# A change to a kernel

A Trainium2 kernel in raw Bass. Each change is traced through the code before it is run; then its result is given, and at the end why.

## The inputs

From the reference program:

~~~python
D_MODEL = 1024
BATCH = 1
SEQ = 256
DEPTH = 2
D_FF = 2816
N_EVEN = (DEPTH + 1) // 2
N_ODD = DEPTH // 2
N_ADA = 9
EPS = 1e-6
NEG_INF = -1e30
Q_BLOCK = 128
CONV_WIDTH = 512
CONV_GROUPS = 8
CONV_TAPS = 3
MLA_HEADS = 8
MLA_NOPE = 64
MLA_ROPE = 32
MLA_V = 64
Q_LORA = 256
KV_LORA = 128
ROPE_THETA = 10000.0
HY_IN = 3 * CONV_WIDTH + Q_LORA + KV_LORA + MLA_ROPE
HY_MIX = CONV_WIDTH + MLA_HEADS * MLA_V
NSA_HEADS = 16
NSA_KV_HEADS = 2
NSA_GROUP = NSA_HEADS // NSA_KV_HEADS
NSA_DK = 64
CMP_BLOCK = 32
CMP_STRIDE = 16
CMP_HID = 128
SLC_BLOCK = 64
N_SEL = 8
WINDOW = 512
FORCE_SCORE = 1e4
NSA_KV_W = 2 * NSA_KV_HEADS * NSA_DK
NSA_IN = NSA_HEADS * NSA_DK + 3 * NSA_KV_W + 3 * NSA_HEADS
N_MIXERS = 2
CONV_WIDTH_2 = 31
N_HEADS = 8
HEAD_DIM = 64
QK_WIDTH = N_HEADS * 2 * HEAD_DIM
V_WIDTH = N_HEADS * 2 * HEAD_DIM
RMS_EPS = 1e-6
SUBLN_EPS = 1e-5
LN_EPS = 1e-5
N_CONV_LAYERS = (DEPTH + 1) // 2
N_ATTN_LAYERS = DEPTH // 2
_drawn_inputs = setup_inputs
def setup_inputs(seed=0):
    out = dict(first_inputs(seed))
    for name, value in second_inputs(seed + 1).items():
        if name != "x":
            out[name + "_2"] = value
    return out
def setup_inputs(seed=0):
    import zlib
    import numpy as np
    out = dict(_drawn_inputs(seed))
    spreads = {}
    factors = {'norm_g': 3.615,
     'hy_q_norm': 8.0,
     'hy_kv_norm': 8.0,
     'nsa_cmp_pe': 21.264,
     'nsa_gate_b': 23.262,
     'attn_lambda_q1_2': 6.694,
     'attn_lambda_q2_2': 3.944,
     'conv_b_pw1_2': 2.667,
     'conv_ln_b_2': 2.809}
    for name, (base, spread) in spreads.items():
        noise = np.random.default_rng([zlib.crc32(name.encode()), seed]).standard_normal(out[name].shape)
        drawn = base * np.exp(spread * noise) if base else spread * noise
        out[name] = __import__('jax').numpy.asarray(drawn.astype(out[name].dtype))
    for name, factor in factors.items():
        out[name] = (out[name] * factor).astype(out[name].dtype)
    return out
~~~

## The kernel

This version passes the check below. Parts that the changes do not touch are left out, as marked.

~~~python
import math
from contextlib import ExitStack
from itertools import groupby
import numpy as np
import concourse.bass as bass
from concourse import mybir
F32 = mybir.dt.float32
F32R = mybir.dt.float32r
BF16 = mybir.dt.bfloat16
I32 = mybir.dt.int32
ALU = mybir.AluOpType
ACT = mybir.ActivationFunctionType
AXX = mybir.AxisListType.X
P = 128
T = 256
TT = T // P
D = 1024
KD = D // P
# ... lines 19 to 21 left out
SLAB = 2048
EPS = 1e-6
# ... lines 24 to 31 left out
def inv_freq():
    half = 16
# ... lines 34 to 36 left out
    at = 0
# ... lines 38 to 66 left out
    def take(self, name, n=1):
        v = self.get(name, 0)
        self[name] = v + n
        return v
def program(nc, x_in, pos_in, vec_in, con_in, ada_in, stream_in, out):
    ctx = ExitStack()
    with ctx:
        def sb(name, shape, dt=F32):
            return ctx.enter_context(nc.sbuf_tensor(name, shape, dt))
        def ps(name, shape):
            return ctx.enter_context(nc.psum_tensor(name, shape, F32))
        def sem(name):
            return ctx.enter_context(nc.semaphore(name))
        raw = [sb(f"raw{s}", [P, SLAB]) for s in range(3)]
        hi = [sb(f"hi{s}", [P, SLAB], F32R) for s in range(3)]
        lo = [sb(f"lo{s}", [P, SLAB], F32R) for s in range(3)]
# ... lines 83 to 85 left out
        hf = sb("hf", [P, KD, T])
        h_hi = sb("h_hi", [P, KD, T], F32R)
        h_lo = sb("h_lo", [P, KD, T], F32R)
        silu = sb("silu", [P, 2 * T])
        gf = sb("gf", [P, 2 * T])
        g_hi = sb("g_hi", [P, 2 * T], F32R)
        g_lo = sb("g_lo", [P, 2 * T], F32R)
        z_hi = sb("z_hi", [P, 2 * T], F32R)
        z_lo = sb("z_lo", [P, 2 * T], F32R)
# ... lines 95 to 100 stand in the diff
        mod = sb("mod", [P, 2 * NADA * KD])
        gain = sb("gain", [P, KD])
        gate = sb("gate", [P, KD])
        gate_bias = sb("gate_bias", [P, KD])
        eps_ = sb("eps", [P, 2])
        ln_eps = sb("ln_eps", [P, 1])
        ident = sb("ident", [P, P])
# ... lines 108 to 121 left out
        kT = sb("kT", [P, KD, T])
# ... lines 123 to 133 left out
        Y = ps("Y", [P, KD, T])
        AB = ps("AB", [P, 2, 512])
        M = ps("M", [P, 512])
        N = ps("N", [P, 512])
# ... lines 138 to 143 left out
        lo_done = [sem(f"lo_done{s}") for s in range(3)]
        used = [sem(f"used{s}") for s in range(3)]
# ... lines 146 to 155 left out
        x_new = sem("x_new")
        sq_ready = sem("sq_ready")
        pair_ready = sem("pair_ready")
        y_ready = sem("y_ready")
        stat_ready = sem("stat_ready")
# ... lines 161 to 167 stand in the diff
        silu_done = sem("silu_done")
        gf_done = sem("gf_done")
        ghi_done = sem("ghi_done")
        glo_done = sem("glo_done")
# ... lines 172 to 191 left out
        p_ready = sem("p_ready")
        t_ready = sem("t_ready")
        pt_ready = sem("pt_ready")
        pv_done = sem("pv_done")
# ... lines 196 to 202 stand in the diff
        maps_ready = sem("maps_ready")
        head_var = sem("head_var")
        head_root = sem("head_root")
        nsa_ot = sem("nsa_ot")
# ... lines 207 to 233 left out
        def mm3(out_, w_hi, w_lo, r_hi, r_lo, start, stop, **kw):
            nc.tensor.matmul(out_, w_hi, r_hi, start=start, stop=False, **kw)
            nc.tensor.matmul(out_, w_hi, r_lo, start=False, stop=False, **kw)
            return nc.tensor.matmul(out_, w_lo, r_hi, start=False, stop=stop, **kw)
        block = ctx.enter_context(nc.Block())
        plan = [("begin",)]
        for n in range(6):
            layer, j = divmod(n, 3)
            plan.append(("norm", n))
            plan.append([("ffn", 2 * layer + j // 2), ("hybrid",) if layer == 0 else ("nsa",)][j == 1])
            plan.append(("add", n))
        plan.append(("final",))
        for n in range(6):
            layer, j = divmod(n, 3)
            plan.append(("norm", 6 + n))
            plan.append([("ffn", 4 + 2 * layer + j // 2), ("conformer",) if layer == 0 else ("diff",)][j == 1])
            plan.append(("add", 6 + n))
        plan.append(("end",))
        NSLAB = sum({"ffn": 3 * NSTEP, "hybrid": 14, "nsa": 16, "conformer": 12, "diff": 16}.get(kind, 0)
# ... lines 253 to 270 stand in the diff
        BANKS = ((0, 1), (2, 3), (4, 5), (6, 7))
        def tail_first(kind, n=6):
            return n % 3 != 1 if kind == "add" else kind == "final" or 0 < n < 6 and n % 3 != 2
        def place(kind, n=6):
            ks = [k for part in (TAIL if tail_first(kind, n) else BANKS) for k in part]
            return {k: i for i, k in enumerate(ks)}
# ... lines 277 to 372 left out
        def pre_gain(n):
            l, j = divmod(n - 6, 3)
            return v("mix_pre", l * KD, KD) if j == 1 else v("ffn_pre", (2 * l + j // 2) * KD, KD)
# ... lines 376 to 381 stand in the diff
        ab_tok = by_token(AB[:, :, :])
        def tok(t_):
            return t_[:, :].rearrange("p (t n) -> p t n", t=TT)
        def result_bank(eng, c, n, b):
            last = c["slab"] - c["ahead"] - 1
            if n % 3 == 1:
                j = last - 3 + b
                eng.wait_ge(used[j % 3], j // 3 + 1)
            elif b < len(TAIL) - 1:
                eng.wait_ge(y_ready, 4 * (n // 3 * 2 + n % 3 // 2) + b + 1)
            else:
                eng.wait_ge(used[last % 3], last // 3 + 1)
        @block.sync
        def _(sp):
            c = Count()
            def load(slot, slab, n):
                if not isinstance(n, int) or n:
                    sp.wait_ge(lo_done[slot], n)
                sp.dma_start(raw[slot][:, :], stream_in[bass.ds(slab, 1), :, :].rearrange("a p n -> (a p) n")
                             ).then_inc(raw_in[slot], 16)
# ... lines 402 to 404 left out
            def load_unit(slot, first, part, n):
                if not isinstance(n, int) or n:
                    sp.wait_ge(lo_done[slot], n)
                sp.dma_start(raw[slot][:, :].rearrange("p (s n) -> p s n", s=2),
                             stream_in[bass.ds(first, 2), :, part * SLAB // 2:(part + 1) * SLAB // 2].rearrange(
                                 "s p n -> p s n")).then_inc(raw_in[slot], 16)
# ... lines 411 to 418 left out
            def begin():
# ... lines 420 to 425 left out
                sp.dma_start(hf[:, :, :].rearrange("p k t -> p (k t)")[:, 0:NCON], con_in).then_inc(con_loaded, 16)
# ... lines 427 to 429 left out
                for n in range(2):
                    half = slice(n * SLAB, (n + 1) * SLAB)
                    sp.dma_start(ada_raw[:, 0, half], ada_in[3, :, half]).then_inc(ada_late[n], 16)
# ... lines 433 to 473 left out
            def end():
                for k in range(0, KD, 2):
                    sp.wait_ge(x_new, c["x_new"] - KD + k + 2)
# ... lines 477 to 485 left out
        def _(pe):
            c = Count()
            def slab():
                j = c.take("slab")
                pe.wait_ge(lo_done[j % 3], j // 3 + 1)
# ... lines 491 to 496 left out
            def keep_warm(n):
                for _ in range(n):
                    nc.tensor.matmul(AB[:, 1, :], zero_b[:, 0:P], zero_b[:, :], start=True, stop=True)
            def begin():
# ... lines 501 to 526 left out
                for j in range(PAIR):
                    for k in range(KD // 2):
                        nc.tensor.matmul(first_bank(3)[:, j * WIDE:(j + 1) * WIDE], w[k][:, j * P:(j + 1) * P],
                                         cact[:, k:k + 1].to_broadcast([P, WIDE]), start=(j == 0 and k == 0), stop=False,
                                         skip_group_check=True)
                spread()
                pe.wait_ge(ada_part, KD // 2)
                for j in range(PAIR):
                    mm = nc.tensor.matmul(first_bank(3)[:, j * WIDE:(j + 1) * WIDE], ada_acc[:, j * P:(j + 1) * P],
                                          one[:, 0:1].to_broadcast([P, WIDE]), start=False, stop=True,
                                          skip_group_check=True)
                mm.then_inc(ada_first, 1)
            def sums(parts, ones_):
                for i, (done, n, sq) in enumerate(parts):
                    pe.wait_ge(done, n)
                    for t in range(TT):
                        mm = nc.tensor.matmul(M[:, t * WIDE:(t + 1) * WIDE], sq[:, t * P:(t + 1) * P], ones_[:, 0:WIDE],
                                              start=(i == 0 and t == 0), stop=(i == len(parts) - 1),
                                              skip_group_check=True)
# ... lines 546 to 560 left out
            def tree_sums(sq, kind, n=6):
                s0, p0, at = c.take("sq", KD), c.take("pair", 3), place(kind, n)
                parts = [(sq_ready, s0 + at[k] + 1, sq[:, k, :]) for k in (4, 5, 6, 7)]
# ... lines 564 to 567 left out
            def stat_tree(sq, kind, n=6):
                tree_sums(sq, kind, n)
                spread(fill=(4, 5))
            def norm(n):
# ... lines 572 to 577 stand in the diff
                        pe.wait_ge(ada_mod, ADA_MIX[1] + 1)
                    stat_tree(hf, "norm", n)
                c.take("h", KD)
            def wait_h(k):
                pe.wait_ge(h_ready, c["h"] - KD + k + 1)
            def unit(slot):
                return [w[slot][:, :].rearrange("p (s k n) -> p k s n", s=2, k=KD // 2) for w in (hi, lo)]
            def mm3_tok(out_, k, t, w_hi, w_lo, start, stop):
                at = slice(t * P, (t + 1) * P)
                nc.tensor.matmul(out_, h_hi[:, k, at], w_hi, start=start, stop=False)
                nc.tensor.matmul(out_, h_hi[:, k, at], w_lo, start=False, stop=False)
                return nc.tensor.matmul(out_, h_lo[:, k, at], w_hi, start=False, stop=stop)
            def up(slot, part):
                w_hi, w_lo = unit(slot)
# ... lines 592 to 595 left out
                mm.then_inc(used[slot], 1)
            def first_up():
                c.take("half")
                js = [c.take("slab") for _ in range(2)]
                for part, j in enumerate(js):
                    pe.wait_ge(lo_done[j % 3], j // 3 + 1)
                    w_hi, w_lo = unit(j % 3)
                    for kk in range(KD // 2):
                        k = part * KD // 2 + kk
                        if k:
                            wait_h(k)
                            for t in range(TT):
                                mm = mm3_tok(y_tok[:, t], k, t, w_hi[:, kk], w_lo[:, kk], False, k == KD - 1)
                            continue
                        pe.wait_ge(hh_ready, c["h"] - KD + 1)
                        for t in range(TT):
                            for w in (w_hi, w_lo):
                                nc.tensor.matmul(y_tok[:, t], h_hi[:, 0, t * P:(t + 1) * P], w[:, 0], start=w is w_hi,
                                                 stop=False)
                        wait_h(0)
                        for t in range(TT):
                            nc.tensor.matmul(y_tok[:, t], h_lo[:, 0, t * P:(t + 1) * P], w_hi[:, 0], start=False,
                                             stop=False)
                    mm.then_inc(used[j % 3], 1)
# ... lines 620 to 626 left out
            def by_chunk(banks):
                js = [c.take("slab") for _ in banks]
                half = c.take("half") + 1
                pe.wait_ge(hh_ready, c["h"] - KD + 1)
                for i, (j, bank) in enumerate(zip(js, banks)):
                    s_ = j % 3
                    pe.wait_ge(*((lo_half, half) if i else (lo_done[s_], j // 3 + 1)))
# ... lines 634 to 638 left out
                for j, bank in zip(js, banks):
                    for cc in range(2):
                        nc.tensor.matmul(bank[:, cc * T:(cc + 1) * T], hi[j % 3][:, cc * P:(cc + 1) * P], h_lo[:, 0, :],
                                         start=False, stop=False, skip_group_check=True)
                for k in range(1, KD):
                    wait_h(k)
                    for i, (j, bank) in enumerate(zip(js, banks)):
                        s_ = j % 3
                        if i == 1 and k == KD // 2:
                            pe.wait_ge(lo_done[s_], j // 3 + 1)
                        for cc in range(2):
                            at = k * 2 * P + cc * P
                            mm = mm3(bank[:, cc * T:(cc + 1) * T], hi[s_][:, at:at + P], lo[s_][:, at:at + P],
                                     h_hi[:, k, :], h_lo[:, k, :], False, k == KD - 1,
# ... lines 653 to 668 stand in the diff
                                 t_hi[:, cc * T:(cc + 1) * T], t_lo[:, cc * T:(cc + 1) * T],
                                 first and n % 2 == 0 and cc == 0, False, skip_group_check=True)
# ... lines 671 to 680 stand in the diff
                ring = step_slots(c.take("slab", 3 * NSTEP - 3))
                def step(i, ada, first=False, last=False):
                    pe.wait_ge(lo_done[ring[0][0]], i + (ring[0][1] + 1))
                    up(ring[0][0], 0)
                    if first:
                        turn_gated(i + g0)
                    pe.wait_ge(lo_done[ring[1][0]], i + (ring[1][1] + 1))
                    up(ring[1][0], 1)
                    pe.wait_ge(lo_done[ring[2][0]], i + (ring[2][1] + 1))
# ... lines 690 to 694 left out
                    down(ring[2][0], first=first, between=behind if last else None)
                    if not last:
                        behind()
                step(1, n_ada > 0, first=True)
# ... lines 699 to 701 left out
                        step(i, ada)
                step(NSTEP - 1, NSTEP - 1 <= n_ada, last=True)
                j = c.take("slab")
                pe.wait_ge(lo_done[j % 3], j // 3 + 1)
# ... lines 706 to 711 stand in the diff
                stat_tree(hf, "final")
            READERS = {"a": read_act, "d": read_dve, "c": cu_done, "y": yc_done, "h": hid_ready, "m": cmp_copied,
                       "g": gate_in, "e": lam_exp}
            def result(*readers):
# ... lines 716 to 722 left out
            def halves(bank):
# ... lines 724 to 727 left out
            def features(outs, paced=False):
                w_hi, w_lo, done = slab()
# ... lines 730 to 737 left out
            def tokens(outs, n, between=None):
                w_hi, w_lo, done = slab()
# ... lines 740 to 751 left out
            def out_product_of(h0):
                parts_of = {}
                def part(j, chunks):
                    if chunks[0] == 0:
                        parts_of[j] = slab()
                    w_hi, w_lo, done = parts_of[j]
                    for k in chunks:
                        pe.wait_ge(h_ready, h0 + k + 1)
# ... lines 760 to 766 left out
            def turn(n_chunks):
                for m in range(n_chunks // 2):
                    bank = result((h_ready, c["h"] + KD - n_chunks + 2 * m + 2))
# ... lines 770 to 776 left out
            def attention(groups, lead, lag, beside=None):
                g0 = c.take("grp", len(groups))
                b0 = c.take("batch", groups[-1]["batch"] + 1)
                def scores(g):
# ... lines 781 to 787 left out
                    if "mask" in gr:
                        bank = score_bank(g, lead)
                        w = gr["room"] if not gr.get("flat") else 2 * gr["room"]
                        for u, (q_ap, k_ap) in enumerate(gr["units"]):
                            nc.tensor.matmul(bank[:, u * w:(u + 1) * w], q_ap, k_ap, start=(u == 0), stop=False,
                                             skip_group_check=True)
# ... lines 794 to 796 left out
                        nc.tensor.matmul(out_, l_ap, r_ap.unsqueeze(1).to_broadcast([P, n, r]), start=False, stop=True,
                                         skip_group_check=True).then_inc(s_ready, 1)
# ... lines 799 to 966 left out
            def nsa():
# ... lines 968 to 1062 left out
                part = out_product_of(c["h"])
# ... lines 1064 to 1074 left out
            def conformer():
# ... lines 1076 to 1097 left out
            def diff():
# ... lines 1099 to 1105 left out
                bank = result("e")
# ... lines 1107 to 1109 left out
                def feature_half(cc):
                    if cc == 0:
                        held["slab"], held["outs"] = slab(), halves(result("d"))
                    w_hi, w_lo, done = held["slab"]
# ... lines 1114 to 1119 left out
                def token_half(t):
                    if t == 0:
                        held["slab"], held["outs"] = slab(), halves(result("a"))
                    w_hi, w_lo, done = held["slab"]
# ... lines 1124 to 1129 left out
                def turn_pair(pair):
                    pe.wait_ge(ot_ready, pair + 1)
                    bank = result((h_ready, c["h"] + 2 * pair + 2))
# ... lines 1133 to 1155 left out
                part = out_product_of(c["h"])
# ... lines 1157 to 1172 left out
        def _(pool):
            c = Count()
            def tree(sq, kind, n=6):
                s0, p0, at = c.take("sq", KD), c.take("pair", 3), place(kind, n)
                pool.wait_ge(sq_ready, s0 + at[1] + 1)
                nc.gpsimd.tensor_tensor(sq[:, 0, :], sq[:, 0, :], sq[:, 1, :], ALU.add).then_inc(pair_ready, 1)
                pool.wait_ge(sq_ready, s0 + at[3] + 1)
                nc.gpsimd.tensor_tensor(sq[:, 2, :], sq[:, 2, :], sq[:, 3, :], ALU.add).then_inc(pair_ready, 1)
                pool.wait_ge(pair_ready, p0 + 2)
                nc.gpsimd.tensor_tensor(sq[:, 0, :], sq[:, 0, :], sq[:, 2, :], ALU.add).then_inc(pair_ready, 1)
            for kind, *a in plan:
                if kind == "conformer" or kind == "norm" and a[0] >= 6:
# ... lines 1185 to 1191 stand in the diff
                if kind == "ffn" and a[0] == 5:
                    pool.wait_ge(x_new, X_BEFORE[8])
                    nc.gpsimd.memset(kz[0:64, :, 1, :], 0.0).then_inc(kz_zeroed, 1)
                    nc.gpsimd.memset(kz[64:128, :, 0, :], 0.0).then_inc(kz_zeroed, 1)
                    pool.wait_ge(kz_zeroed, 2)
        @block.scalar
        def _(act):
            c = Count()
            def link(ins):
                act_n = c.take("link") + 1
                ins.then_inc(act_link, 1)
                act.wait_ge(act_link, act_n)
            def split(slot, n):
                if not isinstance(n, int) or n:
                    act.wait_ge(used[slot], n)
                act.wait_ge(raw_in[slot], n * 16 + 16)
                nc.scalar.activation(hi[slot][:, :], raw[slot][:, :], ACT.Copy).then_inc(hi_done[slot], 1)
# ... lines 1209 to 1214 left out
            def ahead(n=2):
# ... lines 1216 to 1229 left out
            def deviation(eps=eps_):
                act.wait_ge(stat_ready, c.take("stat") + 1)
                nc.scalar.activation(root[:, :], M[:, 0:TT * WIDE:WIDE], ACT.Abs_reciprocal_sqrt, bias=eps[:, 0:1]).then_inc(sqrt_ready, 1)
            def sqrt_table():
                nc.scalar.activation(eps_[:, 1:2], eps_[:, 0:1], ACT.Abs_reciprocal_sqrt)
            def squares(kind, n=6):
                for k, i in place(kind, n).items():
                    if c.get("x_new"):
                        act.wait_ge(x_new, c["x_new"] - KD + i + 1)
                    nc.scalar.activation(hf[:, k, :], x[:, k, :], ACT.Square).then_inc(sq_ready, 1)
            def rope_tables():
# ... lines 1241 to 1248 stand in the diff
                        act.wait_ge(x_new, c["x_new"] - KD + k + 1)
                        nc.scalar.activation(h_hi[:, k, :], x[:, k, :], ACT.Copy, scale=g[:, k:k + 1]
                                             ).then_inc(hh_ready, 1)
                        nc.scalar.activation(hf[:, k, :], x[:, k, :], ACT.Square).then_inc(sq_ready, 1)
                    return
                u0 = c.take("u", KD)
                if n:
                    squares("norm", n)
                    deviation()
                for k in range(KD):
                    act.wait_ge(u_ready, u0 + k + 1)
                    if n < 6:
                        nc.scalar.activation(h_hi[:, k, :], hf[:, k, :], ACT.Identity,
                                             bias=modv(n // 3, 3 * (n % 3), k)).then_inc(hh_ready, 1)
                    else:
                        nc.scalar.activation(h_hi[:, k, :], hf[:, k, :], ACT.Copy).then_inc(hh_ready, 1)
            def g_split(g, to=g_hi):
                act.wait_ge(g_turned, g + 1)
                nc.scalar.activation(to[:, :], N[:, :], ACT.Copy).then_inc(ghi_done, 1)
            def ffn(f):
# ... lines 1269 to 1274 left out
                def silu_of(a, slot, n):
                    act.wait_ge(used[slot], n)
                    if f >= 4:
                        for t in range(TT):
                            ins = nc.scalar.activation(silu[:, t * T:(t + 1) * T], a[:, t], ACT.Silu,
                                                       scale=root[:, t:t + 1])
# ... lines 1281 to 1303 left out
                n_ahead = min(2, NSLAB - c["slab"])
                if n_ahead:
# ... lines 1306 to 1308 left out
                    c.take("stat")
                sqrt_table()
                if n_ahead:
                    next_slab()
# ... lines 1313 to 1342 stand in the diff
                deviation()
                c.take("x_new", KD)
            def start_mixer():
                c["base"] = c["slab"] - c["ahead"]
            def ready(j):
                j += c["base"]
                act.wait_ge(used[j % 3], j // 3 + 1)
            def passing(n=1):
                act.wait_ge(res_ready, c.take("passing", n) + n)
            def halves(bank):
                return [bank[:, 0:T], bank[:, T:2 * T]]
            def bank():
# ... lines 1355 to 1360 left out
            def attention(groups, lead, lag, beside=None, evict=None):
                g0 = c.take("grp", len(groups))
                b0 = c.take("batch", groups[-1]["batch"] + 1)
                for s_, gr in enumerate(groups):
# ... lines 1365 to 1383 left out
                    for u in range(gr.get("heads", len(gr["units"]))):
                        at = u * gr["room"]
                        ins = nc.scalar.activation(
                            pr[:, G % 3, at:at + gr["nk"]], score_bank(s_, lead)[:, at:at + gr["nk"]], ACT.Exp,
                            bias=nmax[:, G % 4, u:u + 1], accum_out=to_sums[:, gr["sums"] + u:gr["sums"] + u + 1])
# ... lines 1389 to 1395 left out
            def turn(n_chunks, gain_=None, first=0, own=None):
                for m in range(n_chunks // 2):
                    bk = bank() if own is None else own
                    act.wait_ge(turned, c.take("turned") + 1)
                    for cc in range(2):
                        k = first + 2 * m + cc
                        scale = 1.0 if gain_ is None else gain_
                        nc.scalar.activation(h_hi[:, k, :], halves(bk)[cc], ACT.Copy, scale=scale
                                             ).then_inc(hh_ready, 1)
            def hybrid():
# ... lines 1406 to 1409 left out
                for n, (to, k1) in enumerate(((0, 2), (2, 1))):
# ... lines 1411 to 1414 left out
                    for k in range(k1):
                        nc.scalar.activation(hf[:, to + k, :], vt[:, n, k * T:(k + 1) * T], ACT.Square
                                             ).then_inc(sq_ready, 1)
# ... lines 1418 to 1428 left out
                nc.scalar.activation(root4[:, :], M[:, 0:2 * TT * WIDE:WIDE], ACT.Abs_reciprocal_sqrt, bias=eps_[:, 0:1]
                                     ).then_inc(sqrt_ready, 1)
# ... lines 1431 to 1436 left out
                nc.scalar.activation(z_hi[:, 0:T], hf[:, 3, :], ACT.Copy).then_inc(lat_hi, 1)
# ... lines 1438 to 1638 left out
        def _(dve):
            c = Count()
            def link(ins):
                n = c.take("link") + 1
                ins.then_inc(dve_link, 1)
                dve.wait_ge(dve_link, n)
            def split(slot, n):
                dve.wait_ge(hi_done[slot], n + 1)
                nc.vector.tensor_tensor(lo[slot][:, :], raw[slot][:, :], hi[slot][:, :].bitcast(F32),
                                        ALU.subtract).then_inc(lo_done[slot], 1)
# ... lines 1649 to 1664 left out
            def second_half():
                if "half_of" in c:
                    low_part(c.pop("half_of"), 1)
# ... lines 1668 to 1770 left out
            def root_of(eps, scale=None):
# ... lines 1772 to 1776 left out
                for step in range(3):
# ... lines 1778 to 1782 left out
                    last = step == 2 and scale is None
# ... lines 1784 to 1794 left out
            def root_of_sqrt(eps=EPS):
                c.take("stat")
                vy, tmp, y = var[:, 0:TT], var[:, TT:2 * TT], root[:, :]
# ... lines 1798 to 1806 left out
            def low_half(n, k):
                dve.wait_ge(hh_ready, c["hh"] + k + 1)
                nc.vector.scalar_tensor_tensor(h_lo[:, k, :], x[:, k, :], pre_gain(n)[:, k:k + 1],
                                               h_hi[:, k, :].bitcast(F32), ALU.mult, ALU.subtract).then_inc(h_ready, 1)
            def square_sum(n):
                dve.wait_ge(sq_ready, SQ_DONE["norm", n])
                for m in (KD // 2, KD // 4):
                    link(nc.vector.tensor_tensor(hf[:, 0:m, :], hf[:, 0:m, :], hf[:, m:2 * m, :], ALU.add))
                nc.vector.tensor_tensor(rstd[:, :], hf[:, 0, :], hf[:, 1, :], ALU.add).then_inc(acc_ready, 1)
            def norm(n):
# ... lines 1817 to 1837 left out
                for k in range(KD + 1):
# ... lines 1839 to 1843 left out
                    if k:
                        j = k - 1
                        dve.wait_ge(hh_ready, hh0 + k)
# ... lines 1847 to 1853 left out
                        ins.then_inc(h_ready, 1)
# ... lines 1855 to 1870 left out
            def ffn(f):
# ... lines 1872 to 1900 left out
                step(1, y_tok[:, :, B], False, n_ada > 0, True, first=True)
# ... lines 1902 to 1907 left out
                if c["slab"] < NSLAB:
                    split(c["slab"] % 3, c["slab"] // 3)
                gate_lo(g0 + NSTEP - 1, z_hi, z_lo)
                if n_ada == NSTEP - 1:
# ... lines 1912 to 1917 stand in the diff
                j0 = c["slab"]
                n_ahead = min(2, NSLAB - j0)
                def gates_():
                    if n < 6:
                        if c.get("last_mod"):
                            mod_out(c.pop("last_mod"))
                        dve.wait_ge(ada_mod, c["mod"])
                        g_src = modv(n // 3, 3 * (n % 3) + 2, 0, KD)
                    else:
# ... lines 1927 to 1937 stand in the diff
                    if n_ahead:
                        split(j0 % 3, j0 // 3)
                def second_low():
# ... lines 1941 to 1946 stand in the diff
                        result_bank(dve, c, n, b)
                    else:
                        dve.wait_ge(sq_ready, SQ_DONE["add", n] - KD + at[parts[b][-1]] + 1)
                    for k in parts[b]:
                        if n < 6:
                            nc.vector.scalar_tensor_tensor(x[:, k, :], Y[:, k, :], gate[:, k:k + 1], x[:, k, :],
                                                           ALU.mult, ALU.add).then_inc(x_new, 1)
                        else:
                            nc.vector.tensor_scalar(hf[:, k, :], Y[:, k, :], gate[:, k:k + 1],
                                                    gate_bias[:, k:k + 1] if n == 7 else None, ALU.mult,
                                                    *([ALU.add] if n == 7 else [])).then_inc(yg_ready, 1)
                if n % 3 == 1:
# ... lines 1959 to 1969 left out
                    if n >= 6:
                        second_half()
                        out_of(2)
                        out_of(3)
                else:
                    gates_()
                    for b in range(5 if n < 6 else 4):
                        out_of(b)
                    second_low()
                c["slab"] += n_ahead
                c["ahead"] = n_ahead
                if n < 6:
# ... lines 1982 to 1996 stand in the diff
                        j = max(k - 1, 0)
                        dve.wait_ge(dve_link, c["link"] - (1 if 0 < k < KD else 0))
                        nc.vector.tensor_tensor(x[:, j, :], x[:, j, :], hf[:, j, :], ALU.add).then_inc(x_new, 1)
                    if n + 1 in DEFERRED and k >= 2:
                        low_half(n + 1, k - 2)
                    if n + 1 in DEFERRED and k == 4:
                        second_half()
            def final():
                c.take("x_new", KD)
                root_of_sqrt()
                dve.wait_ge(rstd_ready, c["stat"] - c.get("unspread", 0))
                for k in range(KD + 1):
                    if k < KD:
                        nc.vector.scalar_tensor_tensor(x[:, k, :], x[:, k, :], v("final_g", k), N[:, 0:T],
                                                       ALU.mult, ALU.mult).then_inc(x_new, 1)
# ... lines 2012 to 2017 left out
            def ready(j):
                j += c["base"]
                dve.wait_ge(used[j % 3], j // 3 + 1)
            def passing(n=1):
                dve.wait_ge(res_ready, c.take("passing", n) + n)
            def bank():
# ... lines 2024 to 2070 left out
            def turn(n_chunks, gain_=None, first=0, own=None):
                for m in range(n_chunks // 2):
                    bk = bank() if own is None else own
                    dve.wait_ge(hh_ready, c["hh"] - KD + first + 2 * m + 2)
                    for cc in range(2):
# ... lines 2076 to 2082 left out
                        ins.then_inc(h_ready, 1)
            def hybrid():
# ... lines 2085 to 2095 left out
                vh, tmp = var[:, 0:2 * TT], var[:, 2 * TT:4 * TT]
                dve.wait_ge(sqrt_ready, c.take("sqrt") + 1)
# ... lines 2098 to 2449 left out
        for half in range(2):
# ... lines 2451 to 2481 left out
        for half in range(2):
# ... lines 2483 to 2509 left out
    for name, (_, n) in VEC.items():
# ... lines 2511 to 2534 left out
~~~

## The check

Each version is built for the chip and then run in the instruction-level simulator with its race detector on. The run must end, and the outputs must be finite and agree with the reference within bounds. A version can fail by a data race, a semaphore race, a deadlock, NaN or inf, wrong values, a read of memory that it has not written, or a refusal by the build. The simulator fills memory that was never written with NaN and refuses most reads of bytes that still belong to an earlier tile.

## Change 1, to the kernel above

~~~diff
--- before.py
+++ after.py
@@ -95,6 +95,7 @@
         rstd = sb("rstd", [P, T])
         root = sb("root", [P, TT])
         root4 = sb("root4", [P, 2 * TT])
+        half_sq = sb("half_sq", [P, 2 * TT])
         var = sb("var", [P, 8])
         vec = sb("vec", [P, NVEC])
         cact = sb("cact", [P, 8])
@@ -161,7 +162,6 @@
         root_ready = sem("root_ready")
         rstd_ready = sem("rstd_ready")
         u_ready = sem("u_ready")
-        gate_set = sem("gate_set")
         lo_half = sem("lo_half")
         hh_ready = sem("hh_ready")
         h_ready = sem("h_ready")
@@ -196,7 +196,15 @@
         o_read = sem("o_read")
         sqrt_ready = sem("sqrt_ready")
         yg_ready = sem("yg_ready")
-        yg_last = sem("yg_last")
+        half_squared = sem("half_squared")
+        token_var = sem("token_var")
+        token_root = sem("token_root")
+        yt_act = sem("yt_act")
+        yt_dve = sem("yt_dve")
+        yt_turned = sem("yt_turned")
+        x_half = sem("x_half")
+        hh_half = sem("hh_half")
+        h_half = sem("h_half")
         acc_ready = sem("acc_ready")
         g_turned = sem("g_turned")
         ot_ready = sem("ot_ready")
@@ -253,18 +261,18 @@
                     for kind, *_ in plan)
         SQ_DONE, n_sq = {}, 0
         for kind, *a in plan:
-            if kind in ("norm", "final", "conformer") or kind == "add" and a[0] >= 6:
+            if kind in ("norm", "final", "conformer") or kind == "add" and a[0] in (7, 10):
                 n_sq += KD
             elif kind == "hybrid":
                 n_sq += 3
-            if kind == "norm" or kind == "add" and a[0] >= 6:
+            if kind == "norm" or kind == "add" and a[0] in (7, 10):
                 SQ_DONE[kind, a[0]] = n_sq
         X_BEFORE, YG_BEFORE, n_x, n_yg = {}, {}, 0, 0
         for kind, *a in plan:
             if kind == "add":
                 X_BEFORE[a[0]], YG_BEFORE[a[0]] = n_x, n_yg
-                if a[0] >= 6:
-                    n_yg += KD - (a[0] % 3 != 1)
+                if a[0] in (7, 10):
+                    n_yg += KD
             if kind in ("add", "final"):
                 n_x += KD
         TAIL = ((KD - 2,), (0, 1), (2, 3), (4, 5), (KD - 1,))
@@ -376,6 +384,15 @@
         def y_bank(b):
             return Y[:, 2 * b:2 * b + 2, :].rearrange("p k t -> p (k t)")
         ysq = kT
+        BY_TOKEN = (6, 8, 9, 11)
+        def pair_of(t_, q):
+            return t_[:, 2 * q:2 * q + 2, :].rearrange("p k t -> p (k t)")
+        def token_bank(eng, c, n, q):
+            if q < 3:
+                eng.wait_ge(y_ready, 16 + 3 * BY_TOKEN.index(n) + q + 1)
+            else:
+                last = c["slab"] - c["ahead"] - 1
+                eng.wait_ge(used[last % 3], last // 3 + 1)
         def by_token(banks):
             return banks.rearrange("p t (s n) -> p t s n", s=2)
         y_tok = by_token(Y[:, 0:2 * TT, :].rearrange("p (t s) n -> p t (s n)", t=TT))
@@ -572,6 +589,7 @@
                 if n in DEFERRED:
                     c.take("sq", KD)
                 elif n >= 6:
+                    pe.wait_ge(x_new, X_BEFORE[6] + KD)
                     stat(KD, ones[1024])
                 elif n:
                     if n == 2:
@@ -653,16 +671,12 @@
                                      skip_group_check=True)
                         if k == KD - 1:
                             mm.then_inc(used[s_], 1)
-            def down(slot, t_hi=g_hi, t_lo=g_lo, first=False, last=None, between=None):
+            def down_features(slot, t_hi=g_hi, t_lo=g_lo, first=False, last=None, between=None):
                 for i, n in enumerate(range(KD) if last is None else [k for part in TAIL for k in part]):
                     if i == KD // 2 and between:
                         between()
                     if last is not None and n == KD - 1:
-                        if last < 6:
-                            pe.wait_ge(x_new, X_BEFORE[last] + 1)
-                        else:
-                            pe.wait_ge(sq_ready, SQ_DONE["add", last] - KD + 1)
-                            pe.wait_ge(yg_ready, YG_BEFORE[last] + 1)
+                        pe.wait_ge(x_new, X_BEFORE[last] + 1)
                     for cc in range(2):
                         at = cc * D + n * P
                         mm = mm3(Y[:, n, :], hi[slot][:, at:at + P], lo[slot][:, at:at + P],
@@ -671,10 +685,55 @@
                     if last is not None and n in (KD - 2, 1, 3, 5):
                         mm.then_inc(y_ready, 1)
                 mm.then_inc(used[slot], 1)
+            def down_tok(slot, t_hi=g_hi, t_lo=g_lo, first=False, last=None, between=None):
+                for q in range(2 * TT):
+                    t, b = divmod(q, 2)
+                    if q == TT and between:
+                        between()
+                    for cc in range(2):
+                        at, col = cc * T + t * P, slice(cc * D + b * 512, cc * D + b * 512 + 512)
+                        mm = mm3(y_bank(q), t_hi[:, at:at + P], t_lo[:, at:at + P], hi[slot][:, col], lo[slot][:, col],
+                                 first and cc == 0, False, skip_group_check=True)
+                    if last is not None and q < 3:
+                        mm.then_inc(y_ready, 1)
+                mm.then_inc(used[slot], 1)
+            def turn_tokens(n, t):
+                i = BY_TOKEN.index(n)
+                for b, bank in enumerate((M, N)):
+                    pe.wait_ge((yt_act, yt_dve)[b], 2 * i + t + 1)
+                    if t:
+                        pe.wait_ge(x_half, KD * i + KD // 2 * (b + 1))
+                    for kk in range(KD // 2):
+                        mm = nc.tensor.transpose(bank[:, kk * P:(kk + 1) * P],
+                                                 pair_of(kT, 2 * t + b)[:, kk * P:(kk + 1) * P], ident[:, :])
+                    mm.then_inc(yt_turned, 1)
+            def first_up_by_token(n):
+                c.take("half")
+                js = [c.take("slab") for _ in range(2)]
+                for t in range(TT):
+                    for part, j in enumerate(js):
+                        if t == 0:
+                            pe.wait_ge(lo_done[j % 3], j // 3 + 1)
+                        w_hi, w_lo = unit(j % 3)
+                        for kk in range(KD // 2):
+                            k = part * KD // 2 + kk
+                            if t:
+                                wait_h(k)
+                            else:
+                                pe.wait_ge(h_half, k + 1)
+                            mm = mm3_tok(y_tok[:, t], k, t, w_hi[:, kk], w_lo[:, kk], k == 0, k == KD - 1)
+                        if t:
+                            mm.then_inc(used[j % 3], 1)
+                        elif part == 0:
+                            turn_tokens(n, 1)
             def ffn(f):
                 q0, n_ada = ADA_FFN.get(f, (0, 0))
                 g0 = c.take("g", NSTEP)
-                first_up()
+                down = down_tok if f >= 4 else down_features
+                if f == 6:
+                    first_up_by_token(8)
+                else:
+                    first_up()
                 if f >= 4:
                     sums([(acc_ready, c.take("acc") + 1, rstd)], ones[1024])
                     c.take("stat")
@@ -706,6 +765,13 @@
                 pe.wait_ge(glo_done, g0 + NSTEP)
                 down(j % 3, z_hi, z_lo, last=f // 2 * 3 + f % 2 * 2)
             def add(n):
+                if n in BY_TOKEN:
+                    keep_warm(4)
+                    turn_tokens(n, 0)
+                    if n != 8:
+                        keep_warm(5)
+                        turn_tokens(n, 1)
+                    return
                 if n >= 6:
                     stat_tree(ysq, "add", n)
             def final():
@@ -1185,7 +1251,7 @@
                     c.take("sq", KD)
                 elif kind in ("norm", "final"):
                     tree(hf, kind, *a)
-                elif kind == "add" and a[0] >= 6:
+                elif kind == "add" and a[0] in (7, 10):
                     tree(ysq, kind, *a)
                 elif kind == "hybrid":
                     c.take("sq", 3)
@@ -1241,8 +1307,22 @@
                 act.wait_ge(rope_in, 1)
                 nc.scalar.activation(turns_[96:128, :], qT[96:128, 1, :], ACT.Sin, scale=small[96:128, 3:4])
                 nc.scalar.activation(turns_[64:96, :], qT[64:96, 3, :], ACT.Sin).then_inc(rope_ready, 1)
+            def rounded_half(n, ks):
+                for k in ks:
+                    act.wait_ge(x_half, KD + k + 1)
+                    nc.scalar.activation(h_hi[:, k, 0:P], x[:, k, 0:P], ACT.Copy, scale=pre_gain(n)[:, k:k + 1]
+                                         ).then_inc(hh_half, 1)
             def norm(n):
                 c.take("hh", KD)
+                if n == 9:
+                    rounded_half(n, range(KD // 2, KD))
+                    g = pre_gain(n)
+                    for k in range(KD):
+                        act.wait_ge(x_new, c["x_new"] - KD + k + 1)
+                        nc.scalar.activation(h_hi[:, k, P:T], x[:, k, P:T], ACT.Copy, scale=g[:, k:k + 1]
+                                             ).then_inc(hh_ready, 1)
+                        nc.scalar.activation(hf[:, k, :], x[:, k, :], ACT.Square).then_inc(sq_ready, 1)
+                    return
                 if n in DEFERRED:
                     g = pre_gain(n)
                     for k in range(KD):
@@ -1313,30 +1393,48 @@
                 c["ahead"] = n_ahead
             def add(n):
                 c.take("x_new", KD)
+                if n in BY_TOKEN:
+                    i = BY_TOKEN.index(n)
+                    def squared(q):
+                        token_bank(act, c, n, q)
+                        nc.scalar.activation(pair_of(hf, q), y_bank(q), ACT.Square, accum_out=half_sq[:, q:q + 1]
+                                             ).then_inc(half_squared, 1)
+                    def token_deviation(t):
+                        act.wait_ge(token_var, 2 * i + t + 1)
+                        nc.scalar.activation(root[:, t:t + 1], var[:, t:t + 1], ACT.Abs_reciprocal_sqrt,
+                                             bias=eps_[:, 0:1]).then_inc(sqrt_ready, 1)
+                    def first_half(t):
+                        act.wait_ge(token_root, 2 * i + t + 1)
+                        nc.scalar.activation(pair_of(kT, 2 * t), y_bank(2 * t), ACT.Copy, scale=root[:, t:t + 1]
+                                             ).then_inc(yt_act, 1)
+                    squared(0)
+                    squared(1)
+                    token_deviation(0)
+                    squared(2)
+                    first_half(0)
+                    squared(3)
+                    if n == 8:
+                        rounded_half(9, range(0, 2))
+                    token_deviation(1)
+                    if n == 8:
+                        rounded_half(9, range(2, 4))
+                    first_half(1)
+                    return
                 if n >= 6:
                     last = c["slab"] - c["ahead"] - 1
-                    for b, ks in enumerate(TAIL if n % 3 != 1 else BANKS):
-                        if n % 3 == 1:
-                            if b:
-                                j = c.take("slab")
-                                if b < 3:
-                                    split(j % 3, j // 3)
-                                else:
-                                    c["slab"] = j
-                            j = last - 3 + b
-                            act.wait_ge(used[j % 3], j // 3 + 1)
-                        else:
-                            result_bank(act, c, n, b)
+                    for b, ks in enumerate(BANKS):
+                        if b:
+                            j = c.take("slab")
+                            if b < 3:
+                                split(j % 3, j // 3)
+                            else:
+                                c["slab"] = j
+                        j = last - 3 + b
+                        act.wait_ge(used[j % 3], j // 3 + 1)
                         for k in ks:
                             bias = v("b_pw2", k) if n == 7 else 0.0
                             nc.scalar.activation(ysq[:, k, :], Y[:, k, :], ACT.Square, bias=bias).then_inc(sq_ready, 1)
-                    if n % 3 == 1:
-                        c["ahead"] = 2
-                    else:
-                        act.wait_ge(gate_set, c.take("gate_set") + 1)
-                        k = KD - 1
-                        nc.scalar.activation(hf[:, k, :], Y[:, k, :], ACT.Copy, scale=gate[:, k:k + 1]
-                                             ).then_inc(yg_last, 1)
+                    c["ahead"] = 2
                     deviation()
             def final():
                 squares("final")
@@ -1912,6 +2010,65 @@
                     c["last_mod"] = q0 + NSTEP - 2
                 if n_ada:
                     c["mod"] = q0 + n_ada
+            def by_token_add(n):
+                i = BY_TOKEN.index(n)
+                def variance(t):
+                    dve.wait_ge(half_squared, 4 * i + 2 * t + 2)
+                    nc.vector.tensor_scalar(var[:, t:t + 1], half_sq[:, 2 * t:2 * t + 1], half_sq[:, 2 * t + 1:2 * t + 2],
+                                            1.0 / D, ALU.add, ALU.mult).then_inc(token_var, 1)
+                def newton(t):
+                    vh, vy, tmp, y = var[:, t:t + 1], var[:, 2 + t:3 + t], var[:, 4 + t:5 + t], root[:, t:t + 1]
+                    dve.wait_ge(sqrt_ready, c.take("sqrt") + 1)
+                    link(nc.vector.scalar_tensor_tensor(vy, vh, EPS, y, ALU.add, ALU.mult))
+                    link(nc.vector.scalar_tensor_tensor(tmp, vy, -0.5, y, ALU.mult, ALU.mult))
+                    nc.vector.scalar_tensor_tensor(y, tmp, 1.5, y, ALU.add, ALU.mult).then_inc(token_root, 1)
+                def second(t):
+                    dve.wait_ge(token_root, 2 * i + t + 1)
+                    nc.vector.tensor_scalar(pair_of(kT, 2 * t + 1), y_bank(2 * t + 1), root[:, t:t + 1], None, ALU.mult
+                                            ).then_inc(yt_dve, 1)
+                def residual(t, *ks):
+                    for k in ks:
+                        b, kk = divmod(k, KD // 2)
+                        dve.wait_ge(yt_turned, 4 * i + 2 * t + b + 1)
+                        at = slice(t * P, (t + 1) * P)
+                        nc.vector.scalar_tensor_tensor(x[:, k, at], (M, N)[b][:, kk * P:(kk + 1) * P], gate[:, k:k + 1],
+                                                       x[:, k, at], ALU.mult, ALU.add).then_inc(x_new if t else x_half, 1)
+                def low(t, *ks):
+                    if n != 8:
+                        return
+                    for k in ks:
+                        at = slice(t * P, (t + 1) * P)
+                        dve.wait_ge(*((hh_ready, c["hh"] + k + 1) if t else (hh_half, k + 1)))
+                        nc.vector.scalar_tensor_tensor(h_lo[:, k, at], x[:, k, at], pre_gain(n + 1)[:, k:k + 1],
+                                                       h_hi[:, k, at].bitcast(F32), ALU.mult, ALU.subtract
+                                                       ).then_inc(h_ready if t else h_half, 1)
+                variance(0)
+                newton(0)
+                second(0)
+                residual(0, 0, 1)
+                variance(1)
+                low(0, 0)
+                residual(0, 2, 3)
+                low(0, 1)
+                newton(1)
+                second(1)
+                if n == 8:
+                    second_half()
+                low(0, 2, 3)
+                for k in range(4, KD):
+                    residual(0, k)
+                    if k > 4:
+                        low(0, k - 1)
+                low(0, KD - 1)
+                for k in range(KD + 1):
+                    if k < KD:
+                        residual(1, k)
+                    if k:
+                        low(1, k - 1)
+                        if n == 9:
+                            low_half(n + 1, k - 1)
+                    if k == 3:
+                        second_half()
             def add(n):
                 c.take("x_new", KD)
                 half = 0.5 if n % 3 != 1 else 1.0
@@ -1927,11 +2084,7 @@
                         l, j = divmod(n - 6, 3)
                         g_src = v("mix_post", l * KD, KD) if j == 1 else v("ffn_post", (2 * l + j // 2) * KD, KD)
                     ins = nc.vector.tensor_scalar(gate[:, :], g_src, half, None, ALU.mult)
-                    if n >= 6 and n % 3 != 1:
-                        ins.then_inc(gate_set, 1)
-                        dve.wait_ge(gate_set, c.take("gate_set") + 1)
-                    else:
-                        link(ins)
+                    link(ins)
                     if n == 7:
                         link(nc.vector.tensor_tensor(gate_bias[:, :], gate[:, :], v("b_pw2", 0, KD), ALU.mult))
                 def first_low():
@@ -1941,6 +2094,13 @@
                     if n_ahead:
                         low_part(j0 + 1, 0)
                         c["half_of"] = j0 + 1
+                if n in BY_TOKEN:
+                    gates_()
+                    second_low()
+                    c["slab"] += n_ahead
+                    c["ahead"] = n_ahead
+                    by_token_add(n)
+                    return
                 parts, at = TAIL if n % 3 != 1 else BANKS, place("add", n)
                 def out_of(b):
                     if n < 6:
@@ -1982,15 +2142,9 @@
                     return
                 root_of_sqrt()
                 dve.wait_ge(rstd_ready, c["stat"] - c.get("unspread", 0))
-                by_act = n % 3 != 1
-                if by_act:
-                    c.take("by_act")
                 for k in range(KD + 2):
                     if k < KD:
-                        if by_act and k == KD - 1:
-                            dve.wait_ge(yg_last, c["by_act"])
-                        else:
-                            dve.wait_ge(yg_ready, YG_BEFORE[n] + at[k] + 1)
+                        dve.wait_ge(yg_ready, YG_BEFORE[n] + at[k] + 1)
                         nc.vector.tensor_tensor(hf[:, k, :], hf[:, k, :], N[:, 0:T], ALU.mult).then_inc(dve_link, 1)
                         c.take("link")
                     if k == 0 or 2 <= k <= KD:
~~~

### Trace

1. Hunks in order.
- New SBUF `half_sq` [128,4], 16 bytes per partition.
- `gate_set` and `yg_last` go; `half_squared`, `token_var`, `token_root`, `yt_act`, `yt_dve`, `yt_turned`, `x_half`, `hh_half`, `h_half` come.
- `SQ_DONE`/`YG_BEFORE` count only adds 7 and 10.
- `BY_TOKEN=(6,8,9,11)`, `pair_of`, `token_bank`.
- PE norm waits on `x_new` before `stat`, which writes M.
- `down` splits into `down_features` and `down_tok`; `turn_tokens` writes M and N; `first_up_by_token` serves f=6; PE `add` changes.
- Pool tree runs for adds 7 and 10 only.
- ACT gains `rounded_half`, a `norm(9)` branch and a token `add`.
- DVE gains `by_token_add`; the `gate_set` wait becomes `link`; the `yg_last` path goes.

2. `down_tok` values. For q=0..3, t,b = (0,0),(0,1),(1,0),(1,1). The stationary operand is `t_hi[:, cc*T+t*P : +P]`, the moving one 512 columns at `cc*D+b*512`, and the output is one 2 KiB bank. For q=3, cc=1 the columns are 1536..2047, inside SLAB=2048. Start is `first and cc == 0`, with one full-width group per bank, so no second start clears another group's bits. The Trainium skill's PSUM page limits a matmul to one bank, and 512 fp32 fills it exactly.

3. Does `down_tok` overwrite y_tok too early in step 1? y_tok is banks 0 and 1. The old order also wrote banks 0 and 1 first, with `between` at n=4; the new one calls it at q=2. The gated product consumed by `down` comes from those banks, so their readers precede it.

4. `y_ready`: four ffns with n<6 give 4 each, 16. Then 3 per token ffn: `16 + 3 * index + q + 1`. For n=6, q=0 waits 17; for n=11, q=2 waits 28. f=4,5,6,7 give last = 6,8,9,11. Bank 3 uses `used[last % 3]`. Because each bank finishes before its release, PE writes a different bank from the one ACT reads, and the removed `sq_ready`/`yg_ready` waits for a shared bank 3 are not needed.

5. Statistics chain, add i. ACT squares q into hf with `accum_out=half_sq[:, q:q+1]`. DVE `variance(t)` waits `4*i+2*t+2`: 2 and 4 for i=0, 14 and 16 for i=3. ACT waits `token_var` 2i+t+1 and writes root; DVE `newton` waits one `sqrt_ready` each, two per add on both sides; its first two steps are linked. The third step raises `token_root`, and both `first_half` and `second` wait on it. The arithmetic is y(1.5 − 0.5(v+eps)y²), correct.

6. Two readers of one Y bank? ACT `first_half(0)` takes bank 0 and `second(0)` bank 1; meanwhile ACT may be in `squared(2)` or `squared(3)`, banks 2 and 3. `second(1)` reads bank 3 after `token_root`, past `squared(3)`, while ACT reads bank 2. No bank is shared.

7. M and N reuse. The t=1 transposes wait `x_half >= KD*i + 4*(b+1)`: for i=1, 12 then 16. Residuals k=0..3 read M and k=4..7 read N, so each bank is drained. `yt_turned` rises 4i+1..4i+4 in the order t0M, t0N, t1M, t1N, matching `4*i+2*t+b+1`. N's earlier reader, the gated split, is closed by `glo_done, g0 + NSTEP`.

8. Would norm 6 hang on `x_new, X_BEFORE[6] + KD`? Six adds plus final make X_BEFORE[6]=56, so the wait is 64, which needs add 6. If norm 6 took this branch it would never pass. DEFERRED's definition is left out, but `silu_of` for f>=4 scales by root and `sums` takes `acc_ready` for every f>=4, which is deferred normalisation of norms 6, 8, 9 and 11; `low_half(n + 1, ...)` at n=9 adds norm 10. The branch therefore serves norm 7, where 64 is exactly add 6 finished. It also protects M from `stat` while residual(1) reads it.

9. Handshake at n=8 (i=1). DVE residual(0,0,1) makes x_half 10; ACT `rounded_half(9, 0..1)` waits 9 and 10. DVE variance(1) needs half_squared 8, made by `squared(3)` before that rounding. low(0,0) waits hh_half 1; residual(0,2,3) makes 12; low(0,1) waits 2; newton(1) needs ACT's `token_deviation(1)`, which follows rounding 0,1 only. ACT rounding 2,3 needs 11 and 12, already made; `first_half(1)` needs newton(1). low(0,2,3) waits 3,4. Residuals 4..7 need only N from t=0. ACT rounds 4..7 in norm(9). No cycle.

10. PE in `first_up_by_token`: part 0 waits h_half 1..4, then `turn_tokens(8,1)` waits yt 4 and x_half 12,16, all reached without PE. Part 1 waits `lo_done`, which DVE's `second_half()` raises after `second(1)`. Then h_half 5..8, and t=1 waits h_ready, which needs yt_turned 7,8, already issued. `used` rises once per slab, in the t=1 trip. Banks 0 and 1 of Y are free: h_half follows x_half, which follows transposes that waited on yt_act and yt_dve. Interleaved transposes write M and N only.

11. Half-row writes: residual(1,k) writes x[:,k,128:256] while ACT reads x[:,k,0:128]; h_hi and h_lo split likewise, disjoint bytes. Whole-row readers wait x_new. The first half is ordered before it, since turn_tokens(t=1) waits x_half. x_new still rises eight per add, in k order, which suits ACT squares, norms and `end`.

12. hf and kT. Squares overwrite hf after the norm's `acc_ready` → sums → root chain; norm(9)'s squares follow half_squared via x_half. kT pairs 0,1 serve t=0 and 2,3 serve t=1; earlier readers (Pool tree, statistics, transposes) are finished before the next write. `keep_warm` writes AB[:,1] after the last gate was split.

13. After add 9, could PE in `diff` write M while residual(1,1..3) still read it? Its opening bank choice is in left-out lines. Statistics in M follow `acc_ready`, after every x_new. The printed lines show no conflict.

14. Counts of removed parts: sq, pair, stat and yg drop together on ACT, Pool, PE and DVE; YG_BEFORE is 0 and 8. `link(ins)` replaces `gate_set`, so gate is complete before residual. Operands are legal: one PSUM tensor input per DVE instruction, and fp32 transposes against fp32 ident.

15. Weighing: no certain fault appears. The riskiest access is the t=1 transpose into M and N under the t=0 residual reads, closed by `pe.wait_ge(x_half, KD * i + KD // 2 * (b + 1))`. The remaining doubt is M in the unseen start of `diff`. The forecast is that the version passes.

Verdict before the run: it passes the check (chance of passing: 81 in 100).

### Result

The version passed the check. It also gave the right result on a Trainium2 chip.

## Why change 1 passed

A near version deadlocked:

~~~text
DeadlockException: Deadlock detected!
simulate(): machine quiescent with 56 timeline(s) still parked — deadlock:
  core 0 I-10150: parked on SemWait { wait: SyncWait { sync_type: semaphore, id: 173, ant_name: Some("token_root"), wait_mode: sem_ge_imm, wait_value: Some(4), wait_reg: None }, receive_overhead_ns: 8 }
  core 0 I-13123: parked on SemWait { wait: SyncWait { sync_type: semaphore, id: 178, ant_name: Some("hh_half"), wait_mode: sem_ge_imm, wait_value: Some(1), wait_reg: None }, receive_overhead_ns: 7 }
[cut]
~~~

From that version to this one:

~~~diff
--- before.py
+++ after.py
@@ -1308,19 +1308,19 @@
                 nc.scalar.activation(turns_[96:128, :], qT[96:128, 1, :], ACT.Sin, scale=small[96:128, 3:4])
                 nc.scalar.activation(turns_[64:96, :], qT[64:96, 3, :], ACT.Sin).then_inc(rope_ready, 1)
+            def rounded_half(n, ks):
+                for k in ks:
+                    act.wait_ge(x_half, KD + k + 1)
+                    nc.scalar.activation(h_hi[:, k, 0:P], x[:, k, 0:P], ACT.Copy, scale=pre_gain(n)[:, k:k + 1]
+                                         ).then_inc(hh_half, 1)
             def norm(n):
                 c.take("hh", KD)
                 if n == 9:
+                    rounded_half(n, range(KD // 2, KD))
                     g = pre_gain(n)
-                    for t in range(TT):
-                        for k in range(KD):
-                            if t:
-                                act.wait_ge(x_new, c["x_new"] - KD + k + 1)
-                            else:
-                                act.wait_ge(x_half, KD + k + 1)
-                            at = slice(t * P, (t + 1) * P)
-                            nc.scalar.activation(h_hi[:, k, at], x[:, k, at], ACT.Copy, scale=g[:, k:k + 1]
-                                                 ).then_inc(hh_ready if t else hh_half, 1)
-                            if t:
-                                nc.scalar.activation(hf[:, k, :], x[:, k, :], ACT.Square).then_inc(sq_ready, 1)
+                    for k in range(KD):
+                        act.wait_ge(x_new, c["x_new"] - KD + k + 1)
+                        nc.scalar.activation(h_hi[:, k, P:T], x[:, k, P:T], ACT.Copy, scale=g[:, k:k + 1]
+                                             ).then_inc(hh_ready, 1)
+                        nc.scalar.activation(hf[:, k, :], x[:, k, :], ACT.Square).then_inc(sq_ready, 1)
                     return
                 if n in DEFERRED:
@@ -1414,5 +1414,9 @@
                     first_half(0)
                     squared(3)
+                    if n == 8:
+                        rounded_half(9, range(0, 2))
                     token_deviation(1)
+                    if n == 8:
+                        rounded_half(9, range(2, 4))
                     first_half(1)
                     return
~~~

The easiest place to break is add 8, where ACT and DVE feed each other while each runs its own stream in order. DVE's `by_token_add` issues `low(0, 0)` and `low(0, 1)` before `newton(1)`, and those wait for `hh_half` 1 and 2. ACT's `first_half(1)` waits for `token_root` 2·1+1+1 = 4, which only `newton(1)` raises.

In the near version every `hh_half` increment sat in `norm(9)`, behind `first_half(1)`. The message names both ends: one wait for `token_root` 4 and one for `hh_half` 1. The remaining parked timelines are likely downstream of this cycle.

The passing version calls `rounded_half(9, range(0, 2))` before `token_deviation(1)`. It needs `x_half` 9 and 10, which `residual(0, 0, 1)` has already raised. DVE can then pass both lows and reach `newton(1)`. Chunks 2 and 3 need `x_half` 11 and 12, raised before `newton(1)`. Chunks 4 to 7 may stay in `norm(9)`, because DVE asks for `hh_half` 5 only after `newton(1)` and `second(1)`.

The deciding rule comes from the code and the message: a wait cannot be met by an increment placed behind a wait that depends on it. The Trainium skill's PSUM page supports the order, calling the ScalarE and VectorE queues strict FIFO.

The trace in hindsight. The forecast was right. Step 9 decided it: it placed rounding 0 and 1 before `token_deviation(1)` and walked `x_half` 10, 11, 12 and `token_root` without finding a cycle. Recounted, its values hold, as do `y_ready` 17 and 28, `half_squared` 14 and 16, X_BEFORE[6] = 56 and `yt_turned` 7 and 8. 

Step 8 inferred DEFERRED, and step 13 guessed about the left-out start of `diff`; step 12's earlier readers of kT and the end of the last gate split are also partly left out. The checker pass settles those doubts for the simulator, and the chip run gave the right result.

To carry over. When one engine's pass is split into halves that another engine consumes mid-way, write both in-order streams side by side and check that each increment precedes, in its own stream, every wait that depends on it.
